# Differential attention: the value operand's high and low parts share one tile, and the AV product with its evacuation is reworked around a two-half PSUM output

A Trainium2 kernel in Tile, reviewed for correctness before it was run.

## The reference

~~~python
import math
import jax, jax.numpy as jnp
from jax import lax
import numpy as np
D_MODEL = 1024
BATCH = 1
SEQ = 512
DEPTH = 1
HEAD_DIM = 64
SWA_Q_HEADS = 8
SWA_KV_HEADS = 2
SWA_GROUP = SWA_Q_HEADS // SWA_KV_HEADS
WINDOW = 128
BLOCK = 128
DIFF_HEADS = 4
DIFF_V_DIM = 2 * HEAD_DIM
N_HEADS_TOTAL = SWA_Q_HEADS + DIFF_HEADS
N_BUCKETS = 32
MAX_DISTANCE = 128
D_FF = 2816
CONV_WIDTH = 3
N_BRANCH = 2
EPS = 1e-6
SWA_Q_W = SWA_Q_HEADS * HEAD_DIM
SWA_KV_W = SWA_KV_HEADS * HEAD_DIM
DIFF_QK_W = DIFF_HEADS * 2 * HEAD_DIM
DIFF_V_W = DIFF_HEADS * DIFF_V_DIM
IN_SPLITS = (SWA_Q_W, SWA_KV_W, SWA_KV_W, DIFF_QK_W, DIFF_QK_W, DIFF_V_W, N_BRANCH * D_MODEL)
IN_WIDTH = sum(IN_SPLITS)
kernel_name = "hybrid_swa_sink_diffattn_convffn"
def rms_norm(x, g):
    xf = x.astype(jnp.float32)
    y = xf * lax.rsqrt(jnp.mean(xf * xf, axis=-1, keepdims=True) + EPS)
    return (y * g.astype(jnp.float32)).astype(x.dtype)
def t5_bucket(rel):
    n = jnp.maximum(rel, 0)
    max_exact = N_BUCKETS // 2
    nf = jnp.maximum(n, 1).astype(jnp.float32)
    large = max_exact + (jnp.log(nf / max_exact) / math.log(MAX_DISTANCE / max_exact)
                         * (N_BUCKETS - max_exact)).astype(jnp.int32)
    large = jnp.minimum(large, N_BUCKETS - 1)
    return jnp.where(n < max_exact, n, large)
def swa_sink_attention(q, k, v, sinks, bias_tab):
    B, S = q.shape[0], q.shape[1]
    nb = S // BLOCK
    qb = q.reshape(B, nb, BLOCK, SWA_KV_HEADS, SWA_GROUP, HEAD_DIM)
    kb = k.reshape(B, nb, BLOCK, SWA_KV_HEADS, HEAD_DIM)
    vb = v.reshape(B, nb, BLOCK, SWA_KV_HEADS, HEAD_DIM)
    pad = ((0, 0), (1, 0), (0, 0), (0, 0), (0, 0))
    kk = jnp.concatenate([jnp.pad(kb, pad)[:, :-1], kb], axis=2)
    vv = jnp.concatenate([jnp.pad(vb, pad)[:, :-1], vb], axis=2)
    s = jnp.einsum('bnqhgd,bnkhd->bnhgqk', qb, kk).astype(jnp.float32) * (HEAD_DIM ** -0.5)
    qi = jnp.arange(BLOCK)[:, None]
    kj = jnp.arange(2 * BLOCK)[None, :]
    rel = BLOCK + qi - kj
    band = (rel >= 0) & (rel < WINDOW)
    valid = band[None] & ((jnp.arange(nb)[:, None, None] > 0) | (kj[None] >= BLOCK))
    bias = jnp.take(bias_tab.astype(jnp.float32), t5_bucket(rel), axis=0)
    bias = bias.transpose(2, 0, 1).reshape(SWA_KV_HEADS, SWA_GROUP, BLOCK, 2 * BLOCK)
    s = jnp.where(valid[None, :, None, None], s + bias[None, None], -jnp.inf)
    sink = jnp.broadcast_to(sinks.astype(jnp.float32).reshape(1, 1, SWA_KV_HEADS, SWA_GROUP, 1, 1),
                            s.shape[:-1] + (1,))
    p = jax.nn.softmax(jnp.concatenate([s, sink], axis=-1), axis=-1)[..., :-1]
    o = jnp.einsum('bnhgqk,bnkhd->bnqhgd', p.astype(v.dtype), vv)
    return o.reshape(B, S, SWA_Q_HEADS * HEAD_DIM)
def diff_attention(q, k, v, lam, bias_tab):
    B, S = q.shape[0], q.shape[1]
    nb = S // BLOCK
    qblocks = jnp.moveaxis(q.reshape(B, nb, BLOCK, DIFF_HEADS, 2, HEAD_DIM), 1, 0)
    k_pos = jnp.arange(S)
    tab = bias_tab.astype(jnp.float32)
    def one_block(args):
        qi, n = args
        s = jnp.einsum('bqhcd,bkhcd->bhcqk', qi, k).astype(jnp.float32) * (HEAD_DIM ** -0.5)
        rel = (n * BLOCK + jnp.arange(BLOCK))[:, None] - k_pos[None, :]
        bias = jnp.take(tab, t5_bucket(rel), axis=0).transpose(2, 0, 1)
        s = jnp.where((rel >= 0)[None, None, None], s + bias[None, :, None], -jnp.inf)
        p = jax.nn.softmax(s, axis=-1)
        a = (p[:, :, 0] - lam * p[:, :, 1]).astype(v.dtype)
        return jnp.einsum('bhqk,bkhe->bqhe', a, v)
    out = lax.map(one_block, (qblocks, jnp.arange(nb)))
    return jnp.moveaxis(out, 0, 1).reshape(B, S, DIFF_HEADS, DIFF_V_DIM)
def causal_dwconv(u, w, b):
    C = u.shape[-1]
    y = lax.conv_general_dilated(u, w.reshape(CONV_WIDTH, 1, C).astype(u.dtype),
                                 window_strides=(1,), padding=[(CONV_WIDTH - 1, 0)],
                                 dimension_numbers=('NWC', 'WIO', 'NWC'),
                                 feature_group_count=C)
    return y + b.astype(u.dtype)
def split_cols(z, sizes):
    outs, off = [], 0
    for sz in sizes:
        outs.append(z[..., off:off + sz])
        off += sz
    return outs
def setup_inputs(seed: int = 0) -> dict:
    key = jax.random.key(seed)
    ks = jax.random.split(key, 24)
    f32 = jnp.float32
    def nrm(k, shape, scale):
        return jax.random.normal(k, shape, f32) * scale
    return {
        "x": nrm(ks[0], (BATCH, SEQ, D_MODEL), 1.0),
        "rel_bias": nrm(ks[1], (N_BUCKETS, N_HEADS_TOTAL), 0.5),
        "g_mix": 1.0 + nrm(ks[2], (DEPTH, D_MODEL), 0.02),
        "w_in": nrm(ks[3], (DEPTH, D_MODEL, IN_WIDTH), D_MODEL ** -0.5),
        "qn_a": 1.0 + nrm(ks[4], (DEPTH, HEAD_DIM), 0.02),
        "kn_a": 1.0 + nrm(ks[5], (DEPTH, HEAD_DIM), 0.02),
        "sinks": nrm(ks[6], (DEPTH, SWA_Q_HEADS), 0.5),
        "qn_b": 1.0 + nrm(ks[7], (DEPTH, HEAD_DIM), 0.02),
        "kn_b": 1.0 + nrm(ks[8], (DEPTH, HEAD_DIM), 0.02),
        "lam_q1": nrm(ks[9], (DEPTH, HEAD_DIM), 0.1),
        "lam_k1": nrm(ks[10], (DEPTH, HEAD_DIM), 0.1),
        "lam_q2": nrm(ks[11], (DEPTH, HEAD_DIM), 0.1),
        "lam_k2": nrm(ks[12], (DEPTH, HEAD_DIM), 0.1),
        "subln_b": 1.0 + nrm(ks[13], (DEPTH, DIFF_V_DIM), 0.02),
        "w_br_a": nrm(ks[14], (DEPTH, SWA_Q_W, D_MODEL), SWA_Q_W ** -0.5),
        "w_br_b": nrm(ks[15], (DEPTH, DIFF_V_W, D_MODEL), DIFF_V_W ** -0.5),
        "w_o": nrm(ks[16], (DEPTH, D_MODEL, D_MODEL), D_MODEL ** -0.5),
        "g_ffn": 1.0 + nrm(ks[17], (DEPTH, D_MODEL), 0.02),
        "w_up": nrm(ks[18], (DEPTH, D_MODEL, 2 * D_FF), D_MODEL ** -0.5),
        "conv_w": nrm(ks[19], (DEPTH, CONV_WIDTH, 2 * D_FF), CONV_WIDTH ** -0.5),
        "conv_b": nrm(ks[20], (DEPTH, 2 * D_FF), 0.02),
        "w_down": nrm(ks[21], (DEPTH, D_FF, D_MODEL), D_FF ** -0.5),
    }
def reference(x, rel_bias, g_mix, w_in, qn_a, kn_a, sinks, qn_b, kn_b, lam_q1, lam_k1,
              lam_q2, lam_k2, subln_b, w_br_a, w_br_b, w_o, g_ffn, w_up, conv_w, conv_b, w_down):
    B, S = x.shape[0], x.shape[1]
    bias_a = rel_bias[:, :SWA_Q_HEADS]
    bias_b = rel_bias[:, SWA_Q_HEADS:]
    for l in range(DEPTH):
        lam_init = 0.8 - 0.6 * math.exp(-0.3 * l)
        h = rms_norm(x, g_mix[l])
        z = h @ w_in[l]
        qa, ka, va, qb, kb, vb, gl = split_cols(z, IN_SPLITS)
        qa = rms_norm(qa.reshape(B, S, SWA_Q_HEADS, HEAD_DIM), qn_a[l])
        ka = rms_norm(ka.reshape(B, S, SWA_KV_HEADS, HEAD_DIM), kn_a[l])
        va = va.reshape(B, S, SWA_KV_HEADS, HEAD_DIM)
        ya = swa_sink_attention(qa, ka, va, sinks[l], bias_a)
        qb = rms_norm(qb.reshape(B, S, DIFF_HEADS, 2, HEAD_DIM), qn_b[l])
        kb = rms_norm(kb.reshape(B, S, DIFF_HEADS, 2, HEAD_DIM), kn_b[l])
        vb = vb.reshape(B, S, DIFF_HEADS, DIFF_V_DIM)
        lam = (jnp.exp(jnp.sum(lam_q1[l].astype(jnp.float32) * lam_k1[l].astype(jnp.float32)))
               - jnp.exp(jnp.sum(lam_q2[l].astype(jnp.float32) * lam_k2[l].astype(jnp.float32)))
               + lam_init)
        ob = diff_attention(qb, kb, vb, lam, bias_b)
        yb = (rms_norm(ob, subln_b[l]) * (1.0 - lam_init)).reshape(B, S, DIFF_V_W)
        gates = jax.nn.sigmoid(gl.reshape(B, S, N_BRANCH, D_MODEL).astype(jnp.float32)).astype(x.dtype)
        mixed = gates[:, :, 0] * (ya @ w_br_a[l]) + gates[:, :, 1] * (yb @ w_br_b[l])
        x = x + mixed @ w_o[l]
        h = rms_norm(x, g_ffn[l])
        u = causal_dwconv(h @ w_up[l], conv_w[l], conv_b[l])
        ug, uv = u[..., :D_FF], u[..., D_FF:]
        x = x + (jax.nn.silu(ug) * uv) @ w_down[l]
    return x
_first_inputs = setup_inputs
def setup_inputs(seed=0):
    import zlib
    import numpy as np
    out = dict(_first_inputs(seed))
    spreads = {}
    factors = {'g_mix': 3.209,
     'qn_a': 8.0,
     'kn_a': 8.0,
     'sinks': 8.0,
     'qn_b': 5.743,
     'kn_b': 6.392,
     'lam_q1': 8.0,
     'lam_k1': 8.0,
     'subln_b': 6.216,
     'g_ffn': 4.106,
     'conv_b': 4.116}
    for name, (base, spread) in spreads.items():
        noise = np.random.default_rng([zlib.crc32(name.encode()), seed]).standard_normal(out[name].shape)
        drawn = base * np.exp(spread * noise) if base else spread * noise
        out[name] = __import__('jax').numpy.asarray(drawn.astype(out[name].dtype))
    for name, factor in factors.items():
        out[name] = (out[name] * factor).astype(out[name].dtype)
    return out
_narrow_inputs = setup_inputs
def setup_inputs(seed=0):
    out = dict(_narrow_inputs(seed))
    wider = {'sinks': 12.0, 'lam_k1': 3.28, 'lam_q2': 12.0, 'lam_k2': 12.0}
    for name, times in wider.items():
        mean = out[name].mean()
        out[name] = (mean + times * (out[name] - mean)).astype(out[name].dtype)
    return out
_drawn_inputs = setup_inputs
def setup_inputs(seed=0):
    import zlib
    import numpy as np
    out = dict(_drawn_inputs(seed))
    spreads = {}
    factors = {}
    for name, (base, spread) in spreads.items():
        noise = np.random.default_rng([zlib.crc32(name.encode()), seed]).standard_normal(out[name].shape)
        drawn = base * np.exp(spread * noise) if base else spread * noise
        out[name] = __import__('jax').numpy.asarray(drawn.astype(out[name].dtype))
    for name, factor in factors.items():
        out[name] = (out[name] * factor).astype(out[name].dtype)
    return out
~~~

## The kernel before

This version passed the check below.

Parts that the change does not touch are left out, as marked.

~~~python
import math
from contextlib import ExitStack
import numpy as np
import concourse.bass as bass
import concourse.tile as tile
from concourse import mybir
from concourse.masks import make_identity
from concourse._compat import with_exitstack
F32 = mybir.dt.float32
F32R = mybir.dt.float32r
I32 = mybir.dt.int32
BF16 = mybir.dt.bfloat16
AF = mybir.ActivationFunctionType
ALU = mybir.AluOpType
AX = mybir.AxisListType
P = 128
S = 512
D = 1024
NK = D // P
HD = 64
NT = S // P
N_BUCKETS = 32
MAX_DISTANCE = 128
DFF = 2816
NF = DFF // P
EPS = 1e-6
NEG = -1e30
RSQRT_MAGIC = float(0x5F3759DF)
LAM_INIT = 0.8 - 0.6 * math.exp(-0.0)
TOEP = 384
C_GMIX = 0
C_GFFN = 8
C_SUBLN = 16
C_QNA = 17
C_KNA = 18
C_QNB = 19
C_KNB = 20
C_SINK = 21
C_FAR = 29
C_LAM = 33
C_HEAD = C_LAM
C_CW = C_LAM + 256
C_CB = C_CW + 3 * 2 * NF
C_N = C_CB + 2 * NF
U_QA, U_KV, U_DA, U_VB, U_DB = 0, 4, 6, 10, 14
U_BRA = 18
U_GATE = 22
U_BRB = 38
U_WO = 42
U_UP = 50
U_DN = 94
U_N = U_DN + 6 * 4
NH = NF // 2
R11, R12, R21, R22, T1, T2, T3, T4 = range(8)
DN_ORDER = (R11, T1, T2, R21, T3, R22, T4)
F_ORDER = [f + NH * j for f in range(NH) for j in range(2)]
FILL = dict(r=[5, 9, 13, 16], o=[6, 10, 14, 16], e=[5, 1, 1, 40], kv=4, up=3, warm=8, q=7, k=19, k2=4,
# ... lines 58 to 62 left out
AHEAD = 1
EARLY = 5
@with_exitstack
def tile_decoder_layer(ctx: ExitStack, tc: tile.TileContext, x4, wall, cst_d, relb_d, oneh_d, xn_d, out):
    nc = tc.nc
    const = ctx.enter_context(tc.tile_pool(name="const", bufs=1))
    wraw = ctx.enter_context(tc.tile_pool(name="wraw", bufs=3))
    whip = ctx.enter_context(tc.tile_pool(name="whip", bufs=3))
    big = ctx.enter_context(tc.tile_pool(name="big", bufs=1))
    stat = ctx.enter_context(tc.tile_pool(name="stat", bufs=2))
    psum = ctx.enter_context(tc.tile_pool(name="psum", bufs=8, space=bass.MemoryType.PSUM))
    dram = ctx.enter_context(tc.tile_pool(name="dram", bufs=1, space=bass.MemoryType.DRAM))
# ... lines 75 to 79 left out
    def slot(tag, bufs, dt=F32R):
        return big.tile([P, S], dt, tag=tag, name=nm(tag), bufs=bufs)
# ... lines 82 to 87 left out
    def y_tile():
        return big.tile([P, 4, S], F32R, tag="y", name=nm("y"), bufs=2)
    def pj():
        return psum.tile([P, S], F32, tag="ps", name=nm("pj"))
    def at():
        return psum.tile([P, S], F32, tag="ps", name=nm("at"))
    cst = const.tile([P, C_N], F32, name="cst")
    ident = const.tile([P, P], F32, name="ident")
    ones = const.tile([P, P], F32R, name="ones")
    def split_unit(i, width, eng):
        raw = wraw.tile([P, 1024], F32, tag="raw", name=nm("raw"))
        src = wall[i] if i < U_N else tsum[(i - U_N) // 6][(i - U_N) % 6]
        nc.sync.dma_start(raw[:, :width], src[:, :width])
        hi = whip.tile([P, 1024], F32R, tag="hi", name=nm("whi"))
        lo = whip.tile([P, 1024], F32R, tag="lo", name=nm("wlo"))
# ... lines 103 to 105 left out
    tsum = [dram.tile([6, P, 1024], F32, name=f"tsum{i}") for i in range(4)]
# ... lines 107 to 124 left out
    def wunit(u):
# ... lines 126 to 130 left out
        return units.pop(u)
    def mm3(ps, a, b, start, stop, skip=False):
        nc.tensor.matmul(ps, a[0], b[0], start=start, stop=False, skip_group_check=skip)
        nc.tensor.matmul(ps, a[0], b[1], start=False, stop=False, skip_group_check=skip)
        nc.tensor.matmul(ps, a[1], b[0], start=False, stop=stop, skip_group_check=skip)
    def rsqrt(v, shape, tag, times=None):
        y = stat.tile(shape, F32, tag=tag + "y", name=nm("y"))
        t = stat.tile(shape, F32, tag=tag + "t", name=nm("t"))
# ... lines 139 to 150 left out
    def token_sums(a, between):
        ps = at()
        for t in range(NT):
            nc.tensor.matmul(ps[:, 2 * t:2 * t + 2], a[:, t * P:(t + 1) * P], ones[:, 0:2].bitcast(F32),
                             start=True, stop=True)
            between()
        return ps[:, 0:2 * NT].rearrange("p (t j) -> p t j", j=2)[:, :, 0]
    def token_rsqrt(ss, n):
        v = stat.tile([P, NT], F32, tag="tv", name=nm("tv"))
        nc.vector.tensor_scalar(v, ss, 1.0 / n, EPS, ALU.mult, ALU.add)
        return rsqrt(v, [P, NT], "tr")
    def along_free(col, alloc, between=None):
        ch = stat.tile([P, NT], F32R, tag="colh", name=nm("colh"))
        cl = stat.tile([P, NT], F32, tag="coll", name=nm("coll"))
        nc.vector.tensor_copy(ch, col)
        nc.vector.tensor_tensor(cl, col, ch.bitcast(F32), ALU.subtract)
        ps = at()
        for i, part in enumerate((ch.bitcast(F32), cl)):
            dg = alloc().bitcast(F32R)
            for t in range(NT):
                nc.vector.tensor_scalar(dg[:, t * P:(t + 1) * P], ident, part[:, t:t + 1], None, ALU.mult)
            nc.tensor.matmul(ps, ones, dg, start=i == 0, stop=i == 1)
            if between is not None and i == 0:
                between()
        return ps
# ... lines 176 to 179 left out
    at1 = attn_stack.enter_context(tc.tile_pool(name="at1", bufs=1))
    def ztile():
        return at1.tile([P, S], F32, tag="z", name=nm("z"), bufs=4)
    def otile():
        return at1.tile([P, S], F32, tag="o", name=nm("o"), bufs=3)
    zero = at1.tile([P, S], BF16, tag="o", name="zero", bufs=3)
    nc.vector.memset(zero, 0.0)
    ps = at()
    for i in range(FILL["warm"]):
        nc.tensor.matmul(ps, zero[:, :P], zero, start=True, stop=True)
    nc.scalar.dma_start(cst[:, :C_HEAD], cst_d[:, :C_HEAD])
    relb = at1.tile([N_BUCKETS, P], F32, tag="s", name="relb", bufs=3)
    nc.gpsimd.dma_start(relb, relb_d)
    oneh = at1.tile([N_BUCKETS, TOEP], F32, tag="o", name="oneh", bufs=3)
    nc.gpsimd.dma_start(oneh, oneh_d)
    xr = []
    for k in range(NK):
        xr.append(g_slot(F32))
    def load_x(k, c=slice(0, S)):
        nc.sync.dma_start(xr[k][:, c], x4[:, k, c])
    scr1 = dram.tile([12, TOEP], F32, name="scr1")
    scr = dram.tile([P, 12 * TOEP], F32, name="scr")
    relh = at1.tile([N_BUCKETS, P], F32R, tag="s", name="relh", bufs=3)
    rell = at1.tile([N_BUCKETS, P], F32R, tag="s", name="rell", bufs=3)
    onr = at1.tile([N_BUCKETS, TOEP], F32R, tag="o", name="onr", bufs=3)
    def bias_vectors():
        nc.vector.tensor_copy(relh, relb)
        nc.vector.tensor_tensor(rell, relb, relh.bitcast(F32), ALU.subtract)
        nc.vector.tensor_copy(onr, oneh)
        ps = at()
        for i, part in enumerate((relh, rell)):
            nc.tensor.matmul(ps[:, :TOEP], part, onr, start=i == 0, stop=i == 1)
        bt = at1.tile([12, TOEP], F32, tag="s", name="bt", bufs=3)
        nc.vector.tensor_copy(bt, ps[:12, :TOEP])
# ... lines 214 to 216 left out
        a = scr1[:, :]
        nc.gpsimd.dma_start(scr, bass.AP(a.tensor, a.offset, [[0, P], [1, 12 * TOEP]]))
    def split_x(k, c=slice(0, S)):
        if c.start == 0:
            xg.append((xg_slot(), xg_slot()))
        h, l = [t[:, c] for t in xg[k]]
        gcol = cst[:, C_GMIX + k:C_GMIX + k + 1]
        nc.scalar.activation(h, xr[k][:, c], AF.Copy, scale=gcol)
        return nc.vector.scalar_tensor_tensor(l, xr[k][:, c], gcol, h.bitcast(F32), ALU.mult, ALU.subtract)
    xnat = [big.tile([P, 2, D], F32, tag="y", name=nm("xnat"), bufs=2) for _ in range(2)]
    rsum = const.tile([P, NT], F32, name="rsum")
    def load_xnat(i):
        nc.sync.dma_start(xnat[i], xn_d[2 * i:2 * i + 2].rearrange("t p d -> p t d"))
    def square_xnat(t):
        v = xnat[t // 2][:, t % 2, :]
        return nc.scalar.activation(v, v, AF.Square, accum_out=rsum[:, t:t + 1])
    make_identity(nc, ident)
    start = ExitStack()
    start.enter_context(tc.manual_schedule(engines={mybir.EngineType.Activation, mybir.EngineType.DVE}))
    w0 = [wraw.tile([P, 1024], F32, tag="raw", name="raw0")] + [
        whip.tile([P, 1024], F32R, tag=x, name=f"w{x}0") for x in ("hi", "lo")]
    def split_w0(c):
        nc.scalar.activation(w0[1][:, c], w0[0][:, c], AF.Copy)
        nc.vector.tensor_tensor(w0[2][:, c], w0[0][:, c], w0[1][:, c].bitcast(F32), ALU.subtract)
    lower, upper = slice(0, S), slice(S, 2 * S)
# ... lines 242 to 264 left out
    nc.gpsimd.dma_start(cst[:, C_HEAD:], cst_d[:, C_HEAD:])
    def project(u0, width, banks, lead=False):
        banks += [pj() for _ in range(NT)]
        per = 1024 // width
        for u in range(NK // per):
            w = wunit(u0 + u)
            for kk in range(per):
                k = u * per + kk
                wk = [w[i][:, kk * width:(kk + 1) * width] for i in range(2)]
                if k == 0 and lead:
                    for a, b in ((0, 0), (1, 0), (0, 1)):
                        for t in range(NT):
                            nc.tensor.matmul(banks[t][:, :width], xg[k][a][:, t * P:(t + 1) * P], wk[b],
                                             start=(a, b) == (0, 0), stop=False)
                    yield
                    continue
# ... lines 281 to 296 left out
    def project_kv():
        for t in range(NT):
            if t % 2 == 0:
                kv_banks.append(pj())
            for k in range(NK):
                c0 = (k % 4) * 256
# ... lines 303 to 309 left out
    r2tok = const.tile([P, NT], F32, name="r2tok")
    rtok = const.tile([P, NT], F32, name="rtok")
# ... lines 312 to 315 left out
    gqa = const.tile([P, 2], F32, name="gqa")
    nc.vector.tensor_scalar(gqa[:, 0:1], cst[:, C_QNA:C_QNA + 1], HD ** -0.5, None, ALU.mult)
    nc.vector.tensor_scalar(gqa[:, 1:2], cst[:, C_QNB:C_QNB + 1], HD ** -0.5, None, ALU.mult)
    negsink = const.tile([P, 8], F32, name="negsink")
    nc.vector.tensor_scalar(negsink, cst[:, C_SINK:C_SINK + 8], -1.0, None, ALU.mult)
    gsub = const.tile([P, 1], F32, name="gsub")
    nc.vector.tensor_scalar(gsub, cst[:, C_SUBLN:C_SUBLN + 1], 1.0 - LAM_INIT, None, ALU.mult)
    lamp = stat.tile([P, 2, HD], F32, tag="lamp", name="lamp", bufs=1)
    lamv = cst[:, C_LAM:C_LAM + 256].rearrange("p (c j d) -> p c j d", c=2, j=2)
    nc.vector.tensor_tensor(lamp, lamv[:, :, 0, :], lamv[:, :, 1, :], ALU.mult)
    lams = stat.tile([P, 2], F32, tag="lams", name="lams", bufs=1)
    nc.vector.tensor_reduce(lams, lamp, AX.X, ALU.add)
    lame = stat.tile([P, 2], F32, tag="lame", name="lame", bufs=1)
    nc.scalar.activation(lame, lams, AF.Exp)
    neglam = const.tile([P, 1], F32, name="neglam")
    nc.vector.tensor_tensor(neglam, lame[:, 1:2], lame[:, 0:1], ALU.subtract)
    nc.vector.tensor_scalar(neglam, neglam, -LAM_INIT, None, ALU.add)
    late_consts.__exit__(None, None, None)
    def heads_norm(banks, c0, nh, direct=False):
        zs = []
        w = nh * HD
        ss = stat.tile([P, NT, nh], F32, tag="ss", name=nm("ss"), bufs=2)
        for t in range(NT):
            sq = otile()
            nc.scalar.activation(sq[:, :w], banks[t][:, c0:c0 + w], AF.Square)
            nc.vector.tensor_reduce(ss[:, t, :], sq[:, :w].rearrange("p (h d) -> p h d", d=HD), AX.X, ALU.add)
            z = ztile()
            if not direct:
                nc.scalar.activation(z[:, :w], banks[t][:, c0:c0 + w], AF.Copy)
            zs.append(z)
        v = stat.tile([P, NT, nh], F32, tag="hv", name=nm("hv"), bufs=2)
        nc.vector.tensor_tensor(v, ss, r2tok.unsqueeze(2).to_broadcast([P, NT, nh]), ALU.mult)
        nc.vector.tensor_scalar(v, v, EPS, None, ALU.add)
        r = rsqrt(v, [P, NT, nh], f"hn{nh}", rtok.unsqueeze(2).to_broadcast([P, NT, nh]))
        for t in range(NT):
# ... lines 351 to 357 left out
    def pair_T(zs, c0):
        ps = at()
        for t in range(NT):
            nc.tensor.transpose(ps[:, t * P:(t + 1) * P], zs[t][:, c0:c0 + P], ident)
        return ps
    halves = [(slice(0, 64), slice(64, 128)), (slice(64, 128), slice(0, 64))]
    def q_parts(ps, g):
        qs = [qv_slot(), qv_slot()]
        for q, (s, _) in zip(qs, halves):
            nc.scalar.activation(q[s, :], ps[s, :], AF.Copy, scale=g[s])
        for q, (s, o) in zip(qs, halves):
            nc.vector.scalar_tensor_tensor(q[o, :], ps[s, :], g[s], q[s, :].bitcast(F32), ALU.mult, ALU.subtract)
        return qs
    def k_parts(ps, g):
# ... lines 372 to 375 left out
        for k, (s, _) in zip(kh, halves):
            nc.scalar.activation(k[s, :], ps[s, :], AF.Copy, scale=g[s])
        for k, (s, o) in zip(kh, halves):
            nc.scalar.activation(k[o, :], ps[s, :], AF.Copy, scale=g[s])
        for k, l, (s, o) in zip(kh, kl, halves):
            nc.vector.scalar_tensor_tensor(l[s, :], ps[s, :], g[s], k[s, :].bitcast(F32), ALU.mult, ALU.subtract)
        return kh, kl
    def score(ps, q, kh, kl, qsl, ksl):
        nc.tensor.matmul(ps, q[:, qsl], kh[:, ksl], start=True, stop=False)
        nc.tensor.matmul(ps, q[:, qsl], kl[:, ksl], start=False, stop=True)
    def toeplitz(dst, h0, n):
        a = scr[:, :]
        src = bass.AP(a.tensor, a.offset + h0 * TOEP + 127, [[12 * TOEP - 1, P], [TOEP, n], [1, 256]])
        nc.gpsimd.dma_start(dst, src)
    bias_b = at1.tile([P, 4, 256], F32, name="bias_b")
    at2_stack = ExitStack()
    at2 = at2_stack.enter_context(tc.tile_pool(name="at2", bufs=1))
    bias_a = at2.tile([P, 8, 256], F32, name="bias_a")
# ... lines 394 to 397 left out
    G = {}
# ... lines 399 to 409 left out
    def br_a(cp):
        w = wunit(U_BRA + cp)
        for j in range(2):
            c = 2 * cp + j
            ps = pj()
            for k in range(4):
                mm3(ps, cut(w, 4 * j + k), ya[k], start=k == 0, stop=k == 3)
                yield
            nc.vector.scalar_tensor_tensor(G[c], G[c], 1.0, ps, ALU.add, ALU.mult)
    class Stream:
        def __init__(self, *parts):
            self.parts = list(parts)
        def step(self):
            if not self.parts:
                return False
            name, gen, then = self.parts[0]
            try:
# ... lines 427 to 433 left out
        def fill(self, n):
            while n > 0 and self.step():
                n -= 1
        def until(self, name):
# ... lines 438 to 443 left out
    rbc = const.tile([P, S], F32, tag="rbc", name="rbc")
# ... lines 445 to 454 left out
    QA = [None] * 8
    for j in range(4):
        QA[j], QA[4 + j] = q_parts(pair_T(zq, j * P), gqa[:, 0:1])
    vah = at2.tile([P, NT, 2, P], F32R, name="vah")
    vhl = at2.tile([P, NT, 2, P], F32R, name="vhl")
    nc.gpsimd.memset(vah.bitcast(F32), 0.0)
    zk = heads_norm(kv_banks, 0, 2, True)
    for t in range(NT):
        for n in range(2):
            src = kv_banks[t][:, P + n * HD:P + (n + 1) * HD]
            dh = vah[:, t, n, n * HD:(n + 1) * HD]
            nc.scalar.activation(dh, src, AF.Copy, scale=rtok[:, t:t + 1])
            nc.gpsimd.tensor_copy(vhl[:, t, n, n * HD:(n + 1) * HD], dh.bitcast(F32))
            nc.vector.scalar_tensor_tensor(vhl[:, t, n, (1 - n) * HD:(2 - n) * HD], src, rtok[:, t:t + 1],
                                           dh.bitcast(F32), ALU.mult, ALU.subtract)
    fill("k")
    KA, KAL = k_parts(pair_T(zk, 0), cst[:, C_KNA:C_KNA + 1])
# ... lines 472 to 476 left out
    def swa_score(b, n):
        qsl = slice(b * P, (b + 1) * P)
        W = P if b == 0 else 2 * P
        ksl = slice((b + 1) * P - W, (b + 1) * P)
        s = at1.tile([P, 4, 256], F32, tag="s", name=nm("s"), bufs=3)
        mx = stat.tile([P, 4], F32, tag="mx", name=nm("mx"))
        for jj in range(2):
            ps = at()
            for j2 in range(2):
                score(ps[:, j2 * 256:j2 * 256 + W], QA[n * 4 + jj * 2 + j2], KA[n], KAL[n], qsl, ksl)
            for j2 in range(2):
                j = jj * 2 + j2
                nc.vector.tensor_tensor_reduce(s[:, j, :W], ps[:, j2 * 256:j2 * 256 + W],
                                               bias_a[:, n * 4 + j, 256 - W:], 1.0, -3e38,
                                               ALU.add, ALU.max, mx[:, j:j + 1])
        nmx = stat.tile([P, 4], F32, tag="nmx", name=nm("nmx"))
        nc.vector.scalar_tensor_tensor(nmx, mx, -1.0, negsink[:, n * 4:n * 4 + 4], ALU.mult, ALU.min)
        sk = stat.tile([P, 4], F32, tag="sk", name=nm("sk"))
        nc.vector.tensor_tensor(sk, nmx, cst[:, C_SINK + n * 4:C_SINK + n * 4 + 4], ALU.add)
        sm = stat.tile([P, 4], F32, tag="sm", name=nm("sm"))
        for j in range(4):
            nc.scalar.activation(s[:, j, :W], s[:, j, :W], AF.Exp, bias=nmx[:, j:j + 1],
                                 accum_out=sm[:, j:j + 1])
        nc.scalar.activation(sk, sk, AF.Exp)
        nc.vector.tensor_tensor(sm, sm, sk, ALU.add)
        rc = stat.tile([P, 4], F32, tag="rc", name=nm("rc"))
        nc.vector.reciprocal(rc, sm)
        for j in range(4):
            if j % 2:
                nc.scalar.activation(s[:, j, :W], s[:, j, :W], AF.Copy, scale=rc[:, j:j + 1])
            else:
                nc.vector.tensor_scalar(s[:, j, :W], s[:, j, :W], rc[:, j:j + 1], None, ALU.mult)
        swa_s[b, n] = s
    def swa_trans(b, n):
        s = swa_s.pop((b, n))
        nkb = 1 if b == 0 else 2
        for kb in range(nkb):
            ps = at()
            for j in range(4):
                nc.tensor.transpose(ps[:, j * P:(j + 1) * P], s[:, j, kb * P:(kb + 1) * P], ident)
            h = at2.tile([P, S], F32R, tag="pth", name=nm("pth"), bufs=3)
            l = at2.tile([P, S], F32R, tag="ptl", name=nm("ptl"), bufs=3)
            nc.scalar.activation(h, ps, AF.Copy)
            nc.vector.tensor_tensor(l, ps, h.bitcast(F32), ALU.subtract)
            swa_p.setdefault((b, n), []).append((b + 1 - nkb + kb, h, l))
    swa_o = {}
    def swa_av(b, n):
        if n == 0:
            swa_o[b] = otile()
        u = swa_o[b]
        ps = at()
        pT = swa_p.pop((b, n))
        for i, (t, h, _) in enumerate(pT):
            nc.tensor.matmul(ps, vhl[:, t, n, :], h, start=i == 0, stop=False)
        for i, (t, _, l) in enumerate(pT):
            nc.tensor.matmul(ps, vah[:, t, n, :], l, start=False, stop=i == len(pT) - 1)
        s, o = halves[n]
        nc.scalar.activation(u[s, :], ps[o, :], AF.Copy)
        nc.vector.tensor_tensor(u[s, :], ps[s, :], u[s, :], ALU.add)
        if n == 1:
            qsl = slice(b * P, (b + 1) * P)
            uv = u.rearrange("p (j q) -> p j q", j=4)
            nc.scalar.activation(yah[:, :, qsl], uv, AF.Copy)
            nc.gpsimd.tensor_tensor(yal[:, :, qsl], uv, yah[:, :, qsl].bitcast(F32), ALU.subtract)
    nu = len(swa)
    for i in range(nu + 2):
        if i < nu:
            swa_score(*swa[i])
        fill("s1", i)
        if 0 <= i - 1 < nu:
            swa_trans(*swa[i - 1])
        fill("s2", i)
        if 0 <= i - 2:
            swa_av(*swa[i - 2])
        fill("s3", i)
    at2_stack.close()
    at3 = attn_stack.enter_context(tc.tile_pool(name="at3", bufs=1))
    vb = []
    def diff_parts(z, hh):
        qs = q_parts(pair_T(z, hh * 256), gqa[:, 1:2])
        kh, kl = k_parts(pair_T(z, hh * 256 + P), cst[:, C_KNB:C_KNB + 1])
        return qs, kh, kl
    def vb_parts(banks):
        for t in range(NT):
            h = at3.tile([P, S], F32R, tag="vb", name=nm("vbh"), bufs=8)
            l = at3.tile([P, S], F32R, tag="vb", name=nm("vbl"), bufs=8)
            nc.scalar.activation(h, banks[t], AF.Copy, scale=rtok[:, t:t + 1])
            nc.vector.scalar_tensor_tensor(l, banks[t], rtok[:, t:t + 1], h.bitcast(F32), ALU.mult, ALU.subtract)
            vb.append((h, l))
    yb = []
    qkt = {}
    dp, dt = {}, {}
    def diff_score(h, b):
        qs, kh, kl = qkt[h]
        N = (b + 1) * P
        qsl = slice(b * P, (b + 1) * P)
        p = at1.tile([P, 2, S], F32, tag="s", name=nm("p"), bufs=3)
        mx = stat.tile([P, 2], F32, tag="dmx", name=nm("dmx"))
        sm = stat.tile([P, 2], F32, tag="dsm", name=nm("dsm"))
        near = min(N, 256)
        for c in range(2):
            ps = at()
            score(ps[:, :N], qs[c], kh[c], kl[c], qsl, slice(0, N))
            top = -3e38
            if N > near:
                top = stat.tile([P, 1], F32, tag="m2", name=nm("m2"))
                far = cst[:, C_FAR + h:C_FAR + h + 1].to_broadcast([P, N - near])
                nc.vector.tensor_tensor_reduce(p[:, c, 0:N - near], ps[:, 0:N - near], far,
                                               1.0, -3e38, ALU.add, ALU.max, top)
            nc.vector.tensor_tensor_reduce(p[:, c, N - near:N], ps[:, N - near:N], bias_b[:, h, 256 - near:],
                                           1.0, top, ALU.add, ALU.max, mx[:, c:c + 1])
        nmx = stat.tile([P, 2], F32, tag="dnmx", name=nm("dnmx"))
        nc.vector.tensor_scalar(nmx, mx, -1.0, None, ALU.mult)
        for c in range(2):
            nc.scalar.activation(p[:, c, :N], p[:, c, :N], AF.Exp, bias=nmx[:, c:c + 1],
                                 accum_out=sm[:, c:c + 1])
        rc = stat.tile([P, 2], F32, tag="drc", name=nm("drc"))
        nc.vector.reciprocal(rc, sm)
        nc.vector.tensor_tensor(rc[:, 1:2], rc[:, 1:2], neglam, ALU.mult)
        nc.scalar.activation(p[:, 1, :N], p[:, 1, :N], AF.Copy, scale=rc[:, 1:2])
        nc.vector.scalar_tensor_tensor(p[:, 0, :N], p[:, 0, :N], rc[:, 0:1], p[:, 1, :N], ALU.mult, ALU.add)
        dp[h, b] = p
    def diff_trans(h, b):
        p = dp.pop((h, b))
        N = (b + 1) * P
        ath = at3.tile([P, S], F32R, tag="ath", name=nm("ath"), bufs=3)
        atl = at3.tile([P, S], F32R, tag="atl", name=nm("atl"), bufs=3)
        ps = at()
        for kb in range(b + 1):
            nc.tensor.transpose(ps[:, kb * P:(kb + 1) * P], p[:, 0, kb * P:(kb + 1) * P], ident)
        nc.scalar.activation(ath[:, :N], ps[:, :N], AF.Copy)
        nc.vector.tensor_tensor(atl[:, :N], ps[:, :N], ath[:, :N].bitcast(F32), ALU.subtract)
        dt[h, b] = ath, atl
    dpo = {}
    def diff_av(h, b):
        ath, atl = dt.pop((h, b))
        if b == 0:
            dpo[h] = otile(), stat.tile([P, NT], F32, tag="oss", name=nm("oss"))
        o, ss = dpo[h]
        po = at()[:, :P]
        for i, (part, at_) in enumerate(((0, ath), (1, ath), (0, atl))):
            for kb in range(b + 1):
                nc.tensor.matmul(po, at_[:, kb * P:(kb + 1) * P], vb[kb][part][:, h * P:(h + 1) * P],
                                 start=i == 0 and kb == 0, stop=i == 2 and kb == b)
        ob = o[:, b * P:(b + 1) * P]
        nc.scalar.activation(ob, po, AF.Square, accum_out=ss[:, b:b + 1])
        nc.scalar.activation(ob, po, AF.Copy)
    def diff_rms(h):
        o, ss = dpo[h]
        r = token_rsqrt(ss, P)
        for b in range(NT):
            ob = o[:, b * P:(b + 1) * P]
            if b % 2:
                nc.vector.tensor_scalar(ob, ob, r[:, b:b + 1], None, ALU.mult)
            else:
                nc.scalar.activation(ob, ob, AF.Copy, scale=r[:, b:b + 1])
    def diff_out(h):
        o, _ = dpo.pop(h)
        ps = at()
        for b in range(NT):
            nc.tensor.transpose(ps[:, b * P:(b + 1) * P], o[:, b * P:(b + 1) * P], ident)
        nc.scalar.activation(ybt[0][:, h, :], ps, AF.Copy, scale=gsub)
        nc.vector.scalar_tensor_tensor(ybt[1][:, h, :], ps, gsub, ybt[0][:, h, :].bitcast(F32), ALU.mult,
                                       ALU.subtract)
        yb.append((ybt[0][:, h, :], ybt[1][:, h, :]))
    ybt = []
    vbb, db, wb = [], [], {}
    def brb_unit(c):
        if c // 2 not in wb:
            wb[c // 2] = wunit(U_BRB + c // 2)
        return wb[c // 2]
    brb_banks = []
    def br_b_early():
        for c in range(EARLY):
            w = brb_unit(c)
            ps = pj()
            for k in range(3):
                mm3(ps, cut(w, 4 * (c % 2) + k), yb[k], start=k == 0, stop=False)
                yield
            brb_banks.append((ps, w))
    fill("p0")
    qkt[0] = diff_parts(zt[0], 0)
    fill("p1")
    qkt[1] = diff_parts(zt[0], 1)
    fs.until("ga")
    fs.parts += [("vb", project(U_VB, 512, vbb), lambda: vb_parts(vbb))]
    fs.parts += [("ba", br_a(cp), None) for cp in range(4)]
    fs.parts += [("db", project(U_DB, 512, db), z_of(2, db))]
    fs.parts += [("gb", gate(c), None) for c in range(8, 16)]
    fill("p2")
    todo = [(h, b) for h in range(4) for b in range(NT)]
    for i in range(len(todo) + 1):
# ... lines 669 to 678 left out
        if i > 0:
            for u, hb in enumerate(todo):
                if u < len(todo) - 1 and max(u + 2, FILL["v0"]) == i:
                    fs.until("vb")
                    diff_av(*hb)
                    fill("c", u)
# ... lines 685 to 688 left out
        for step, at_unit in ((diff_rms, FILL["r"]), (diff_out, FILL["o"])):
            for h1 in range(4):
                if min(at_unit[h1], len(todo)) == i:
                    if step == diff_out and h1 == 0:
                        fs.until("ba")
                        ybt += [y_tile(), y_tile()]
                    step(h1)
                    fill("d" if step == diff_rms else "e", h1)
                    if step == diff_out and h1 == 2:
                        fs.parts += [("bb", br_b_early(), None)]
    fs.until("gb")
    fs.until("bb")
    attn_stack.close()
    ffn = ctx.enter_context(tc.tile_pool(name="ffn", bufs=1))
    def f_slot():
        return ffn.tile([P, S], F32R, tag="act", name=nm("act"), bufs=9)
    def tmp():
        return ffn.tile([P, S], F32, tag="tmp", name=nm("tmp"), bufs=4)
    def late(u0, grp, cuts, xs, evac):
        ws = [wunit(u0 + c) for c in range(grp)]
        banks = [pj() for _ in range(grp)]
        for k0, k1 in zip(cuts, cuts[1:]):
            for ps, w in zip(banks, ws):
                for k in range(k0, k1):
                    mm3(ps, cut(w, k), xs[k], start=k == 0, stop=k == NK - 1)
        for c, ps in enumerate(banks):
            evac(c, ps)
    def full(c, w, off, nk, xs, evac):
# ... lines 717 to 721 left out
    def mix(c, ps):
        nc.vector.scalar_tensor_tensor(G[8 + c], G[8 + c], 1.0, ps, ALU.add, ALU.mult)
        nc.vector.tensor_tensor(G[c], G[c], G[8 + c], ALU.add)
        h, l = (qv_slot(), qv_slot()) if c < 5 else (f_slot(), f_slot())
        nc.scalar.activation(h, G[c], AF.Copy)
        nc.gpsimd.tensor_tensor(l, G[c], h.bitcast(F32), ALU.subtract)
        mixed.append((h, l))
    last = [cut(w, 4 * (c % 2) + 3) for c, (_, w) in enumerate(brb_banks)]
    for c, (ps, _) in enumerate(brb_banks):
        for part in last[c]:
            nc.tensor.matmul(ps, part, yb[3][0], start=False, stop=False)
    for c in range(EARLY, 8):
        brb_unit(c)
    for c, (ps, _) in enumerate(brb_banks):
        nc.tensor.matmul(ps, last[c][0], yb[3][1], start=False, stop=True)
        mix(c, ps)
    for c in range(EARLY, 8):
        full(c, brb_unit(c), 4 * (c % 2), 4, yb, mix)
    x1, xn = [], []
    acc2 = ffn.tile([P, S], F32, tag="acc", name="acc2")
    def resid(c, ps):
        xr = tmp()
        nc.gpsimd.dma_start(xr, x4[:, c, :])
        t = ffn.tile([P, S], F32, tag="x1", name=nm("x1"), bufs=8)
        nc.vector.scalar_tensor_tensor(t, ps, 0.5, xr, ALU.mult, ALU.add)
        x1.append(t)
        gcol = cst[:, C_GFFN + c:C_GFFN + c + 1]
        h, l = xg_slot(), xg_slot()
        nc.scalar.activation(h, t, AF.Copy, scale=gcol)
        nc.vector.scalar_tensor_tensor(l, t, gcol, h.bitcast(F32), ALU.mult, ALU.subtract)
        xn.append((h, l))
        if c == 0:
            nc.scalar.activation(acc2, t, AF.Square)
        else:
            sq = tmp()
            nc.scalar.activation(sq, t, AF.Square)
            (nc.gpsimd if c < NK - 1 else nc.vector).tensor_tensor(acc2, acc2, sq, ALU.add)
    late(U_WO, 2, (0, 6, 8), mixed, resid)
    for c in range(2, NK):
        full(c, wunit(U_WO + c), 0, NK, mixed, resid)
    rbc2 = const.tile([P, S], F32, tag="rbc", name="rbc2")
    yact = []
    n_act = [0]
    def act_slot():
# ... lines 766 to 771 left out
        if i < 35:
            if i in (27, 31):
                yact.append(big.tile([P, 4, S], F32, tag="y", name=nm("yf"), bufs=2))
            return yact[-1][:, (i - 27) % 4, :]
        return ffn.tile([P, S], F32, tag="act", name=nm("actf"), bufs=9)
    act = {}
    lo_t, hi_t = slice(0, 256), slice(256, 512)
    def combine(f):
# ... lines 780 to 784 left out
        nc.gpsimd.tensor_tensor(s2, s1, a[:, lo_t], ALU.subtract)
        i = nc.gpsimd.tensor_tensor(s4, b[:, lo_t], s2, ALU.add)
        with tc.issue_after(i.ins):
            for piece in adds.get(f, ()):
# ... lines 789 to 793 left out
    def conv(c, ps):
        f, s = F_ORDER[c // 2], c % 2
        ch = s * NF + f
        u = ffn.tile([P, S], F32, tag="u", name=nm("u"), bufs=3)
        nc.vector.tensor_tensor(u, ps, rbc2, ALU.mult)
        y = ffn.tile([P, S], F32, tag="yc", name=nm("yc"), bufs=4)
        cw = [cst[:, C_CW + 3 * ch + i:C_CW + 3 * ch + i + 1] for i in range(3)]
        i = nc.scalar.activation(y, u, AF.Identity, bias=cst[:, C_CB + ch:C_CB + ch + 1], scale=cw[2])
        with tc.issue_after(i.ins):
            for piece in copies.get(c, ()):
                sum_copy(*piece)
        nc.vector.scalar_tensor_tensor(y[:, 1:S], u[:, 0:S - 1], cw[1], y[:, 1:S], ALU.mult, ALU.add)
        nc.vector.scalar_tensor_tensor(y[:, 2:S], u[:, 0:S - 2], cw[0], y[:, 2:S], ALU.mult, ALU.add)
        pair.append(y)
        if s:
            yg, yv = pair
# ... lines 810 to 817 left out
    def split_left(n):
        op, u = steps[n]
        h, l = ((ffn.tile([P, S], F32R, tag="tmp", name=nm("al"), bufs=4) for _ in range(2)) if n < 2 else
                (slot("xg", 16), slot("xg", 16)))
        for j, f in enumerate(range(2 * u, min(2 * u + 2, NH))):
            c = slice(256 * j, 256 * j + 256)
            nc.scalar.activation(h[:, c], act[op, f], AF.Copy)
            nc.vector.tensor_tensor(l[:, c], act[op, f], h[:, c].bitcast(F32), ALU.subtract)
        lefts[n] = h, l
    first = []
    for c in range(2):
        w = wunit(U_UP + c)
        ps = pj()
        for k in range(NK - 1):
            mm3(ps, cut(w, k), xn[k], start=k == 0, stop=False)
        first.append((ps, w))
    for ps, w in first:
        mm3(ps, cut(w, NK - 1), xn[NK - 1], start=False, stop=True)
    def up(c):
        w = wunit(U_UP + c)
        first.append((pj(), w))
        for k in range(NK):
            mm3(first[c][0], cut(w, k), xn[k], start=k == 0, stop=k == NK - 1)
# ... lines 841 to 849 left out
    nc.vector.tensor_copy(rbc2, along_free(col, tmp))
    for c, (ps, w) in enumerate(first):
        conv(c, ps)
    for c in range(4, 2 * NF):
        full(c, wunit(U_UP + c), 0, NK, xn, conv)
        if c >= 2 * NF - 3 and c < 2 * NF - 1:
            split_left(c - 2 * NF + 3)
    x1n = []
    def x1_natural(t, d):
        ps = at()
        for c in range(4):
            nc.tensor.transpose(ps[:, c * P:(c + 1) * P], x1[4 * d + c][:, t * P:(t + 1) * P], ident)
        x1n.append(slot("xg", 16, F32))
        nc.scalar.activation(x1n[-1], ps, AF.Copy)
    def product(op, banks, first):
        n0 = steps.index((op, 0))
        for u in range(6):
            n = n0 + u
            w = wunit(U_DN + 6 * op + u)
            if n + 1 < len(steps) and n > 0:
                split_left(n + 1)
            a = lefts.pop(n)
            for t in range(2):
                for j in range(2 if u < 5 else 1):
                    mm3(banks[t], [a[i][:, 256 * j + P * t:256 * j + P * t + P] for i in range(2)],
                        [w[i][:, 512 * j:512 * j + 512] for i in range(2)],
                        start=first and u == 0 and j == 0, stop=u == 5, skip=not first)
            if op == DN_ORDER[0] and u > 0:
                for i in range(8 * (u - 1) // 5, 8 * u // 5):
                    x1_natural(i // 2, i % 2)
    def temp(tag, bufs):
        return ffn.tile([P, S], F32, tag=tag, name=nm("e" + tag), bufs=bufs)
    def store(i, j, t, v):
        nc.scalar.dma_start(out[(2 * i + t) * P:(2 * i + t + 1) * P, j * S:(j + 1) * S], v)
    chain, n5 = [at(), at()], [at(), at()]
    product(R11, chain, True)
    p1, us, n5s, ws = [], [], [], []
    for t in range(2):
        p1.append(temp("yc", 4))
        nc.vector.tensor_tensor(p1[t], chain[t], x1n[2 * t], ALU.add)
    product(T1, n5, True)
    for t in range(2):
        n5s.append(temp("u", 3))
        nc.vector.tensor_tensor(n5s[t], n5[t], x1n[2 * (2 + t) + 1], ALU.add)
    product(T2, chain, False)
    for t in range(2):
        us.append(temp("yc", 4))
        nc.vector.tensor_tensor(us[t], chain[t], x1n[2 * t + 1], ALU.subtract)
    p2 = [at(), at()]
    product(R21, p2, True)
    for t in range(2):
        nc.vector.tensor_tensor(p1[t], p2[t], p1[t], ALU.add)
        store(0, 0, t, p1[t])
    product(T3, chain, False)
    for t in range(2):
        nc.vector.tensor_tensor(n5s[t], n5s[t], chain[t], ALU.subtract)
        store(1, 1, t, n5s[t])
    product(R22, n5, False)
    for t in range(2):
        nc.vector.tensor_tensor(us[t], n5[t], us[t], ALU.subtract)
        store(0, 1, t, us[t])
    product(T4, chain, False)
    for t in range(2):
        v = x1n[2 * (2 + t)]
        nc.vector.tensor_tensor(v, chain[t], v, ALU.add)
        store(1, 0, t, v)
def _bucket_onehot():
# ... lines 917 to 923 left out
def _layout(x, rel_bias, g_mix, w_in, qn_a, kn_a, sinks, qn_b, kn_b, lam_q1, lam_k1, lam_q2, lam_k2,
# ... lines 925 to 938 left out
    cst[:, C_FAR:C_FAR + 4] = rel_bias[N_BUCKETS - 1, 8:][None]
    for i, l in enumerate((lam_q1, lam_k1, lam_q2, lam_k2)):
        cst[:, C_LAM + 64 * i:C_LAM + 64 * (i + 1)] = l[0][None]
    cst[:, C_CW:C_CB] = conv_w[0].reshape(3, 2 * NF, P).transpose(2, 1, 0).reshape(P, -1)
# ... lines 943 to 973 left out
def kernel(**inputs):
    import concourse.bacc as bacc
    from concourse.bass_utils import run_bass_kernel_spmd
    names = ["in_x_dram", "in_w_dram", "in_c_dram", "in_relb_dram", "in_onehot_dram", "in_xn_dram"]
    nc = bacc.Bacc("TRN2", target_bir_lowering=False, num_devices=1)
    arrays = dict(zip(names, _layout(**inputs)))
    args = [nc.dram_tensor(n, a.shape, mybir.dt.from_np(a.dtype), kind="ExternalInput").ap()
            for n, a in arrays.items()]
    args.append(nc.dram_tensor("out_0_dram", (S, D), F32, kind="ExternalOutput").ap())
# ... lines 983 to 988 left out
~~~

## The change

The high and low parts of V move into one `[P, 2, S]` tile per token block, so one matmul with `ath` as stationary operand streams both parts into two halves of a 256-column PSUM output. The `atl` correction is then added to the first half only. Evacuation copies the second half to SBUF, adds the first half on VectorE, and takes the sum of squares from the finished value, with the squares discarded into PSUM. Per key block this needs two matmuls instead of three, with the same three product terms.

~~~diff
--- before.py
+++ after.py
@@ -557,13 +557,13 @@
         kh, kl = k_parts(pair_T(z, hh * 256 + P), cst[:, C_KNB:C_KNB + 1])
         return qs, kh, kl
     def vb_parts(banks):
         for t in range(NT):
-            h = at3.tile([P, S], F32R, tag="vb", name=nm("vbh"), bufs=8)
-            l = at3.tile([P, S], F32R, tag="vb", name=nm("vbl"), bufs=8)
+            v = at3.tile([P, 2, S], F32R, tag="vb", name=nm("vb"), bufs=4)
+            h, l = v[:, 0, :], v[:, 1, :]
             nc.scalar.activation(h, banks[t], AF.Copy, scale=rtok[:, t:t + 1])
             nc.vector.scalar_tensor_tensor(l, banks[t], rtok[:, t:t + 1], h.bitcast(F32), ALU.mult, ALU.subtract)
-            vb.append((h, l))
+            vb.append(v)
     yb = []
     qkt = {}
     dp, dt = {}, {}
     def diff_score(h, b):
@@ -612,16 +612,19 @@
         ath, atl = dt.pop((h, b))
         if b == 0:
             dpo[h] = otile(), stat.tile([P, NT], F32, tag="oss", name=nm("oss"))
         o, ss = dpo[h]
-        po = at()[:, :P]
-        for i, (part, at_) in enumerate(((0, ath), (1, ath), (0, atl))):
-            for kb in range(b + 1):
-                nc.tensor.matmul(po, at_[:, kb * P:(kb + 1) * P], vb[kb][part][:, h * P:(h + 1) * P],
-                                 start=i == 0 and kb == 0, stop=i == 2 and kb == b)
+        po = at()[:, :2 * P]
+        for kb in range(b + 1):
+            nc.tensor.matmul(po.rearrange("p (a n) -> p a n", a=2), ath[:, kb * P:(kb + 1) * P],
+                             vb[kb][:, :, h * P:(h + 1) * P], start=kb == 0, stop=False)
+        for kb in range(b + 1):
+            nc.tensor.matmul(po[:, :P], atl[:, kb * P:(kb + 1) * P], vb[kb][:, 0, h * P:(h + 1) * P],
+                             start=False, stop=kb == b)
         ob = o[:, b * P:(b + 1) * P]
-        nc.scalar.activation(ob, po, AF.Square, accum_out=ss[:, b:b + 1])
-        nc.scalar.activation(ob, po, AF.Copy)
+        nc.scalar.activation(ob, po[:, P:], AF.Copy)
+        nc.vector.tensor_tensor(ob, po[:, :P], ob, ALU.add)
+        nc.scalar.activation(po[:, :P], ob, AF.Square, accum_out=ss[:, b:b + 1])
     def diff_rms(h):
         o, ss = dpo[h]
         r = token_rsqrt(ss, P)
         for b in range(NT):
~~~

## The check

The check is the build for the chip, then a run in the instruction-level simulator with its race detector on. The run must end, and the outputs must be finite and agree with the reference within bounds. The ways it can end:

A. it passes
B. a data race: two accesses to the same memory (SBUF, PSUM or DRAM) that nothing orders, a PSUM bank conflict among them
C. a semaphore race: a wait that different increments can meet, or an increment or clear that is not ordered with a wait and can change what the wait sees
D. deadlock or hang: instructions wait on each other for ever, whether the build finds the cycle, the simulator stops, or the run times out
E. NaN or inf turns up in an output or on the way
F. wrong values: finite, but they differ from the reference by more than the check allows
G. a read of memory that was never written or still holds another tile's data, or an access out of bounds
H. the build refuses the kernel: no space, an operand or instruction that the hardware rules do not allow, or a check of the builder such as low-precision accumulation
I. the chip stops the program with an error

## The review, before the run

**Accumulation in the `po` bank (least trusted place).** `po` is now 256 fp32 columns, 1 KiB of a 2 KiB bank.
- The kb=0 matmul has `start=kb == 0` and writes all 256 columns. Every later `ath` matmul adds to all 256, and the `atl` matmuls add to columns 0–127 with `start=False`.
- By the Trainium skill's PSUM page, the one starting matmul clears the written bits of the whole bank and then sets those of its own 256 columns. The `atl` matmuls therefore find set bits and accumulate.
- Columns 0–127 hold ath·vh + atl·vh, and columns 128–255 hold ath·vl. Their sum is the old three-term result.
- For b=0 the sequence is one start matmul, then one `atl` matmul with `stop=kb == b` true.

The odd part is that no matmul covering columns 128–255 carries `stop=True`; the only stop names the narrower `po[:, :P]`. On the chip the stop flag has no effect. There is a group check: `mm3` takes `skip`, and `product` passes `skip=not first` when reopening a finished group. Here the group is open when the `atl` matmuls arrive, and their output lies in the same bank and starts at the same address. A check kept per bank is satisfied. One kept per column could object to the read of `po[:, P:]` or to the next start in that bank. This is the main residual risk.

**PSUM collision.** The ACT copy of `po[:, P:]` shares no bytes with the `atl` writes to `po[:, :P]`, but they share a bank. Tile orders same-bank pairs within one tensor, so the copy waits for the last matmul. The DVE add reads `ob`, which that copy wrote, and the Square reads the `ob` that the add wrote. PE, ACT, DVE and ACT therefore touch the bank in a chain. `swa_av` already uses the same ACT-copy then DVE-add pattern.

**Square into PSUM.** `nc.scalar.activation(po[:, :P], ob, AF.Square, accum_out=...)` writes fp32, which ScalarE may do. It overwrites data that the DVE add has already consumed. The squares are never read; only `ss` is. The bank's next tile waits for this access through the release.

**PSUM slots.** Tag `ps` has eight buffers, and `br_b_early` holds five, leaving three. `po` still takes one bank and is retired within the same call, only one DVE and one ACT step later. Its release needs no later allocation, so no slot cycle appears.

**`vb` tiles.** Four tiles of `[P, 2, 512]` with `bufs=4` replace eight of `[P, 512]`: 16 KiB per partition either way. `vb_parts` runs four trips, so no slot is reused. `h` and `l` are disjoint slices; ACT writes `h`, DVE reads `h` and writes `l`. The matmul reads both halves and depends on both writers. The visible users of `vb[kb]` are all in `diff_av`, and they index the new layout.

**Shapes and dtypes.** The moving operand is `[128, 2, 128]` with inner step 1 and an outer step of 512 elements. The output view is `[128, 2, 128]`, contiguous. Both have 256 free elements, below 512, and stay in one bank. Both operands remain F32R and are written as F32R. A three-dimensional matmul operand is new among the visible lines, but it is an ordinary access pattern. The DVE add has one PSUM input, and `ob` is fp32 in SBUF.

**Uninitialised reads.** For every b, all 256 columns are written at kb=0 before any read. `ob` is fully written by the copy before the in-place add.

**`o` and `ss` lifetimes.** `otile()` and `oss` are still allocated at b=0 and consumed by `diff_rms` and `diff_out`. `ob` ends holding the value and `ss[:, b]` the sum of squares, as before.

**Numerics.** The terms are the same; only the fp32 summation order differs. The squared value is the same value that is normalised.

**Semaphores.** None are written by hand in the changed code.

Chances: A 82%, B 2%, C 1%, D 2%, E 1%, F 2%, G 2%, H 7%, I 1%.

Forecast: A.

## The result

The version passed the check. It also gave the right result on a Trainium2 chip.

## Which parts matter

Each of these was run through the same check:

- the change without its part at lines 616 to 623 (from `po = at()[:, :P]`) of the kernel before: was refused by the build ("AssertionError: matmul contraction dimension (K) mismatch: lhsT has 128, rhs has 2 /   line 984, in kernel: tile_decoder_layer(tc, *args) /   line 683, in tile_decoder_layer: diff_av(*hb)")

## Why

The pass rests on the accumulation in `po`, the evacuation chain, and the new layout of `vb`.

**One start for the whole bank.** `po` is 256 fp32 columns, half a bank. Only the kb=0 wide matmul starts (`start=kb == 0`), and it writes all 256 columns. Later wide matmuls add to both halves, and the `atl` matmuls, with `start=False`, add to columns 0–127. At b=3 that is four wide and four narrow matmuls where the old code issued twelve, with the same three product terms. By the Trainium skill, PSUM — Partial Sum Buffer, a starting matmul clears the written bits of its whole bank on the quadrants it touches. A second start, on the first `atl` matmul, would on the chip make it overwrite ath·vh in columns 0–127: finite, wrong values (not run).

**The stop flag.** No matmul that covers columns 128–255 carries a stop; the only one is `stop=kb == b` on `po[:, :P]`. The build and the simulator accepted that. The same skill page says the flag has no observable effect on hardware.

**Evacuation.** Three instructions follow, chained by data:
- `nc.scalar.activation(ob, po[:, P:], AF.Copy)` writes `ob`.
- `nc.vector.tensor_tensor(ob, po[:, :P], ob, ALU.add)` reads and rewrites it.
- `nc.scalar.activation(po[:, :P], ob, AF.Square, accum_out=ss[:, b:b + 1])` reads the result.

The Square therefore cannot overwrite `po[:, :P]` before the add has read it. Tile orders the copy after the last matmul because they share a bank of one tile, although their columns differ. The copy first also keeps the add to one PSUM input; the page says VectorE reads a second PSUM input as zeros without an error. The old code let Square write into `ob` and then copied over it. In the new order that would destroy the value, so the discarded squares go to PSUM, as fp32, which ScalarE may write (slip not run).

**Layout of `vb`.** Each `v` is `[P, 2, S]`, and `vb[kb][:, :, h * P:(h + 1) * P]` keeps all 128 partitions. The run without the part at lines 616 to 623 shows the tie: the old `vb[kb][part]` then indexes the partition dimension, and the build refused it with "lhsT has 128, rhs has 2". The two parts of the change must go together.

**Slots.** Four tiles of 4 KiB per partition replace eight of 2 KiB, 16 KiB either way, and `vb_parts` makes four trips. With `bufs=3` the fourth `v` would wait in `vb_parts` for a slot held by the first. The first is still read by `diff_av` calls later in the code, which at b=3 also need the fourth: a deadlock (not run).

**Not settled.** No run shows how finely open accumulation groups are checked, or whether the change is faster. The wide matmul streams as many columns as the two it replaces, so the saving shown by the code is in the number of matmuls, against one more evacuation instruction per call.

## On a chip

A simulator pass alone would leave open whether the ACT, DVE and PE accesses to one bank stay apart in real time and whether the written bits behave as modelled; the Trainium skill, PSUM — Partial Sum Buffer, says wrong bits give wrong numbers with no error. For this version the stated result answers that as far as a run can: it gave the right result on a Trainium2 chip.

## The review in hindsight

The review was right. The deciding step was the trace of the bank: one start over all 256 columns, so that "The `atl` matmuls therefore find set bits and accumulate". The second was the order of copy, add and Square through `ob`.

It left the missing stop on columns 128–255 as its main doubt and gave a refusal by the build 7%. The run closed that doubt; the lines shown could not, since the group check is not among them.

It noted that the add has one PSUM input but did not say why that matters, namely that the preceding copy is what keeps the add legal. It checked that the users of `vb[kb]` index the new layout, and the run with the old consumer shows that this check was needed.

## What to carry to other kernels

When two products accumulate in one PSUM bank at the same time and one is wider, one starting matmul, issued first and covering every column that is read later, is enough; a further start in that bank before the sums are finished clears the written bits of the whole bank on the quadrants it writes. When two PSUM halves are summed, copy one to SBUF first, since VectorE takes only one PSUM tensor input. When two tiles become one tile with an extra dimension, check every consumer's index: an old leading index now selects partitions.
